# Transformer block: attention, conv feed-forward, bidirectional gated linear attention, MLP

A Trainium2 kernel in Tile, and a series of changes to it. Each change is traced through the code, then its result is given.

The kernel keeps activations transposed in hi and lo, a rounded F32R part and its residual, and forms most weight products from three matmuls per chunk that accumulate in one PSUM group. attention_phase handles 16 heads in pairs: merge interleaves the attention stream with value, query and key projections and the modulation products, and outputs of pairs 0 to 6 pass through ydram before split_y puts them into hi and lo. mixed then runs the output projection with residual and layer norm beside context, which builds the initial states of the gated linear attention. A convolutional feed-forward, the two-direction scan and an MLP follow. The scheduler orders all engines from the traced accesses, and a tile's slot is reused only after every access to the earlier tile.

## The inputs

The reference program's inputs, by name, type and shape:

~~~text
x: float32 [1, 1024, 1024]
w_in: float32 [1, 1024, 3080]
b_forget: float32 [1, 8]
rel_bias: float32 [1, 8, 257]
w_out: float32 [1, 1024, 1024]
ln1_g: float32 [1, 1024]
ln1_b: float32 [1, 1024]
w_up: float32 [1, 1024, 5632]
conv_w: float32 [1, 3, 5632]
conv_b: float32 [1, 5632]
w_down: float32 [1, 2816, 1024]
ln2_g: float32 [1, 1024]
ln2_b: float32 [1, 1024]
c_2: float32 [1, 1024]
ctx_2: float32 [1, 256, 1024]
c_ctx_2: float32 [1024]
ada_w_2: float32 [1, 1024, 6144]
ada_b_2: float32 [1, 6144]
norm1_g_2: float32 [1, 1024]
norm2_g_2: float32 [1, 1024]
mlp_w1_2: float32 [1, 1024, 4096]
mlp_w2_2: float32 [1, 4096, 1024]
gla_w_in_2: float32 [1, 1024, 3072]
gla_w_a1_2: float32 [1, 2, 1024, 16]
gla_w_a2_2: float32 [1, 2, 16, 512]
gla_b_a_2: float32 [1, 2, 512]
gla_g_head_2: float32 [1, 4, 256]
gla_w_o_2: float32 [1, 1024, 1024]
mlstm_w_up_2: float32 [0, 1024, 4096]
mlstm_conv_w_2: float32 [0, 4, 2048]
mlstm_conv_b_2: float32 [0, 2048]
mlstm_w_qkv_2: float32 [0, 3, 512, 4, 4]
mlstm_w_gate_2: float32 [0, 2, 6144, 8]
mlstm_b_gate_2: float32 [0, 2, 8]
mlstm_g_norm_2: float32 [0, 4, 512]
mlstm_skip_2: float32 [0, 2048]
mlstm_w_down_2: float32 [0, 2048, 1024]
pool_w_2: float32 [0, 4, 256, 256]
pool_b_2: float32 [0, 4, 256]
pool_scale_2: float32 [0, 1024]
final_g_2: float32 [1024]
~~~

## The kernel

This version passes the check below. Parts that the changes do not touch are left out, as marked.

~~~python
from collections import deque
from contextlib import ExitStack
import numpy as np
import concourse.bass as bass
import concourse.tile as tile
from concourse import mybir
from concourse.masks import make_identity
F32 = mybir.dt.float32
F32R = mybir.dt.float32r
BF16 = mybir.dt.bfloat16
AF = mybir.ActivationFunctionType
ALU = mybir.AluOpType
PSUM = bass.MemoryType.PSUM
P = 128
D = 1024
T = 1024
NT = T // P
KD = D // P
BIG = 3.0e38
LN_EPS = 1e-5
EPS = 1e-6
ALPHA = 2.0 ** 0.25
DFF = 2816
NCH = DFF // P
NMLP = 4096 // P
LAG = 1
AHEAD = 3
CTXSHARE = 60000
CTXL = 256
HV = 256
QSC = 128.0 ** -0.5
TAU = 16.0
def drain(gen):
    for _ in gen:
        pass
def merge(gens):
    live = [[g, float(total), 0.0] for g, total in gens]
    while live:
        s = min(live, key=lambda e: e[2] / e[1])
        try:
            s[2] += next(s[0]) or 1.0
        except StopIteration:
            live.remove(s)
def build(tc, I, out, dbg=None, stop=None):
    nc = tc.nc
    PE, ACT, DVE, POOL, SP = nc.tensor, nc.scalar, nc.vector, nc.gpsimd, nc.sync
    ctx = ExitStack()
    def pool(stack, name, bufs, **kw):
        return stack.enter_context(tc.tile_pool(name=name, bufs=bufs, **kw))
# ... lines 50 to 53 left out
    banks = {}
    def set_banks(st, n, plan):
        banks.clear()
        for tag, (width, bufs, uses) in plan.items():
            pl = pool(st, f"ps{n}{tag}", bufs, space=PSUM)
            for u in uses.split():
                banks[u] = (pl, tag, 512 * width)
    def acc(use, n=512):
        pl, tag, width = banks[use]
        return pl.tile([P, width], F32, tag=tag, name=use)[:, 0:n]
    ident = const.tile([P, P], F32, name="ident")
    ones = const.tile([P, 1], F32, name="ones")
    mhalf = const.tile([P, 1], F32, name="mhalf")
    POOL.memset(mhalf, -0.5)
    hi = actp.tile([P, KD, T], F32R, name="act_hi")
    lo = actp.tile([P, KD, T], F32R, name="act_lo")
    def split(raw, h, l, scale=None):
        if scale is None:
            ACT.copy(h, raw)
            DVE.tensor_tensor(out=l, in0=raw, in1=h, op=ALU.subtract)
        else:
            ACT.activation(h, raw, AF.Identity, scale=scale)
            DVE.scalar_tensor_tensor(out=l, in0=raw, scalar=scale, in1=h, op0=ALU.mult, op1=ALU.subtract)
    def wlist(name):
        a = I[name]
        n = int(np.prod(a.shape[:-2]))
        if len(a.shape) == 4:
            a = a.rearrange("a b p n -> (a b) p n")
        return [a[i] for i in range(n)]
    def w_get(ap):
        n = ap.shape[-1]
        r = rawp.tile([P, n], F32, tag="raw", name="raw")
        SP.dma_start(out=r, in_=ap)
        h = wp.tile([P, n], F32R, tag="wh", name="wh")
        l = wp.tile([P, n], F32R, tag="wl", name="wl")
        split(r, h, l)
        return h, l
    def mm3(o, ah, al, bh, bl, first, last):
        PE.matmul(out=o, lhsT=ah, rhs=bh, start=first, stop=False)
        PE.matmul(out=o, lhsT=ah, rhs=bl, start=False, stop=False)
        PE.matmul(out=o, lhsT=al, rhs=bh, start=False, stop=last)
    vec = {n: const.tile([P, 8], F32, name=f"v_{n}") for n in ("gs1", "sh1", "gsc", "shc", "gs2", "sh2")}
    ng = const.tile([P, 2, 8], F32, name="ng")
    adab = const.tile([P, 6, 8], F32, name="adab")
    ghead = const.tile([P, 8], F32, name="ghead")
    cs = const.tile([P, 16], F32, name="cs")
    convc = const.tile([P, 2 * NCH, 4], F32, name="convc")
    SP.dma_start(out=convc, in_=I["conv"])
    SP.dma_start(out=ng, in_=I["norms"])
    SP.dma_start(out=adab, in_=I["ada_b_p"])
    SP.dma_start(out=ghead, in_=I["ghead"])
    SP.dma_start(out=cs, in_=I["cs"])
    m2d = tc.dram_tile([P, D], F32, name="m2d")
    m5d = tc.dram_tile([P, D], F32, name="m5d")
    def ada(v, c0, n, ar, ac):
        accs = [ac.tile([P, n], F32, tag="acc", name="ada_acc")]
        if v < 2:
            accs.append(ac.tile([P, n], F32, tag="acc2", name="ada_acc2"))
        for k in range(KD):
            w = ar.tile([P, n], F32, tag="w", name="ada_w")
            SP.dma_start(out=w, in_=I["ada_w"][2 * v + c0 // 512, k][:, c0 % 512:c0 % 512 + n])
            for i, a in enumerate(accs):
                s = cs[:, 8 * i + k:8 * i + k + 1]
                if k == 0:
                    (POOL if v < 2 else DVE).tensor_scalar(out=a, in0=w, scalar1=s, scalar2=0.0, op0=ALU.mult, op1=ALU.add)
                elif v < 2:
                    x = ac.tile([P, n], F32, tag="prod", name="ada_prod", bufs=2)
                    POOL.tensor_scalar(out=x, in0=w, scalar1=s, scalar2=0.0, op0=ALU.mult, op1=ALU.add)
                    POOL.tensor_tensor(out=a, in0=a, in1=x, op=ALU.add)
                else:
                    DVE.scalar_tensor_tensor(out=a, in0=w, scalar=s, in1=a, op0=ALU.mult, op1=ALU.add)
            yield 1
        if v in (2, 5):
            psum = acc("ada", n)
            PE.matmul(out=psum, lhsT=ones.to_broadcast([P, P]), rhs=accs[0], start=True, stop=True)
            o = ac.tile([P, n], F32, tag="acc2", name="ada_o")
            cols = slice(c0, c0 + n)
            SP.dma_start(out=o, in_=I["ada_b"][v:v + 1, cols].to_broadcast([P, n]))
            DVE.tensor_tensor(out=o, in0=o, in1=psum, op=ALU.add)
            SP.dma_start(out=(m2d if v == 2 else m5d)[:, cols], in_=o)
        else:
            hs = slice(c0 // P, (c0 + n) // P)
            for i, a in enumerate(accs):
                psum = acc("ada", n // P)
                for j in range(n // P):
                    PE.matmul(out=psum[:, j:j + 1], lhsT=a[:, j * P:j * P + P], rhs=ones, start=True, stop=True)
                d = vec[{0: ("sh1", "shc"), 1: ("gs1", "gsc"), 3: ("sh2",), 4: ("gs2",)}[v][i]][:, hs]
                DVE.tensor_tensor(out=d, in0=psum, in1=adab[:, v, hs], op=ALU.add)
                if v in (1, 4):
                    DVE.scalar_tensor_tensor(out=d, in0=d, scalar=1.0, in1=ng[:, 0 if v == 1 else 1, hs], op0=ALU.add, op1=ALU.mult)
        yield 1
    ydram = [tc.dram_tile([P, T], F32, name=f"ydram{p}") for p in range(8 if stop == "attn" else 7)]
    def attention_phase():
        st = ExitStack()
        set_banks(st, "a", {"S": (1, 2, "S"), "tp": (1, 3, "ptp ada"), "mm": (1, 2, "proj"), "y": (1, 1, "y")})
        vp = pool(st, "vp", 1)
        ptp = pool(st, "pt", 3)
        bp = pool(st, "bp", 2)
        qkp = pool(st, "qk", 2)
        pp = pool(st, "pp", 5)
        sm = pool(st, "sm", 4)
        f1 = pool(st, "f1", 1)
        ar = pool(st, "ar0", 2)
        Wqk, Wv = wlist("wqk"), wlist("wv")
        Wv0 = wlist("wv0")
        pair = {}
        V = [None] * NT
        def q_out(p, half, psum):
            X0, X1 = pair[p][:2]
            c = slice(half * 512, half * 512 + 512)
            a, b = slice(0, 64), slice(64, 128)
            ACT.activation(X0[a, c], psum[a], AF.Copy, scale=-0.125)
            ACT.activation(X1[b, c], psum[b], AF.Copy, scale=-0.125)
            DVE.scalar_tensor_tensor(out=X0[b, c], in0=psum[a], scalar=-0.125, in1=X0[a, c], op0=ALU.mult, op1=ALU.subtract)
            DVE.scalar_tensor_tensor(out=X1[a, c], in0=psum[b], scalar=-0.125, in1=X1[b, c], op0=ALU.mult, op1=ALU.subtract)
        def k_out(p, half, psum):
            Y0, Y1, Dk = pair[p][2:]
            c = slice(half * 512, half * 512 + 512)
            a, b = slice(0, 64), slice(64, 128)
            ACT.copy(Dk[:, c], psum)
            ACT.copy(Y0[b, c], psum[a])
            ACT.copy(Y1[a, c], psum[b])
            DVE.tensor_tensor(out=Y0[a, c], in0=psum[a], in1=Dk[a, c], op=ALU.subtract)
            DVE.tensor_tensor(out=Y1[b, c], in0=psum[b], in1=Dk[b, c], op=ALU.subtract)
        def alloc_pair(p):
            pair[p] = [qkp.tile([P, T], F32R, tag=n, name=n) for n in ("X0", "X1", "Y0", "Y1", "Dk")]
# ... lines 180 to 192 left out
        zt = f1.tile([P, NT * 8], F32, name="zt")
        def v_proj(g):
            w2 = [w_get(Wv0[i] if g == 0 else Wv[2 * g - 2 + i]) for i in range(2)]
            n = 264 if g == 0 else 256
            for t in range(NT):
                tc_ = slice(t * P, t * P + P)
                psum = acc("proj", n)
                for k in range(KD):
                    wh, wl = w2[k // 4]
                    kc = slice((k % 4) * n, (k % 4) * n + n)
                    PE.matmul(out=psum, lhsT=hi[:, k, tc_], rhs=wh[:, kc], start=(k == 0), stop=False)
                    PE.matmul(out=psum, lhsT=hi[:, k, tc_], rhs=wl[:, kc], start=False, stop=False)
                    PE.matmul(out=psum, lhsT=lo[:, k, tc_], rhs=wh[:, kc], start=False, stop=(k == KD - 1))
                v = vp.tile([P, 4, 2, 64], F32R, tag=f"v{t}", name=f"v{t}")
                V[t] = v
                pv = psum[:, 0:256].rearrange("p (h d) -> p h d", h=4)
                ACT.copy(v[:, :, 0, :], pv)
                DVE.tensor_tensor(out=v[:, :, 1, :], in0=pv, in1=v[:, :, 0, :], op=ALU.subtract)
                if g == 0:
                    ACT.copy(zt[:, t * 8:t * 8 + 8], psum[:, 256:264])
                yield 2600
        alloc_pair(0)
        (qh, ql), (kh, kl) = w_get(Wqk[0]), w_get(Wqk[1])
        pq, pk = [acc("proj") for _ in range(2)], [acc("ptp") for _ in range(2)]
        for k in range(KD):
            r = pp.tile([P, T], F32, tag="P", name="xraw")
            SP.dma_start(out=r, in_=I["xT"][k])
            split(r, hi[:, k, :], lo[:, k, :])
            kc = slice(k * P, k * P + P)
            for half in range(2):
                c = slice(half * 512, half * 512 + 512)
                mm3(pq[half], qh[:, kc], ql[:, kc], hi[:, k, c], lo[:, k, c], k == 0, k == KD - 1)
                mm3(pk[half], kh[:, kc], kl[:, kc], hi[:, k, c], lo[:, k, c], k == 0, k == KD - 1)
        identb = f1.tile([P, P], BF16, name="identb")
        maskb = f1.tile([P, P], BF16, name="maskb")
        make_identity(nc, ident)
        DVE.tensor_copy(out=identb, in_=ident)
        POOL.memset(maskb, 0.0)
        POOL.affine_select(out=maskb, in_=maskb, pattern=[[-1, P]], compare_op=ALU.is_ge, fill=BIG, base=0, channel_multiplier=1)
        POOL.memset(ones, 1.0)
        sel8 = f1.tile([64, 8], F32R, name="sel8")
        selt = f1.tile([64, 8], F32, name="selt")
# ... lines 235 to 237 left out
        bf = f1.tile([8, 1], F32, name="bf")
# ... lines 239 to 242 left out
        cums = f1.tile([64, T], F32R, name="cums")
        def forget_sums():
            fa = pp.tile([P, T], F32, tag="P", name="fa")[0:8]
            fb = pp.tile([P, T], F32, tag="P", name="fb")[0:8]
            POOL.memset(cums.bitcast(F32), 0.0)
            for half in range(2):
                c = slice(half * 512, half * 512 + 512)
# ... lines 250 to 255 left out
                DVE.tensor_scalar(out=fb[:, c], in0=z8, scalar1=bf, scalar2=0.0, op0=ALU.add, op1=ALU.min)
            ACT.activation(fa, fa, AF.Exp, scale=-1.0)
            ACT.activation(fa, fa, AF.Ln, bias=1.0)
            DVE.tensor_tensor(out=fb, in0=fb, in1=fa, op=ALU.subtract)
            DVE.tensor_tensor_scan(out=fa, data0=ones[0:8].to_broadcast([8, T]), data1=fb, initial=0.0, op0=ALU.mult, op1=ALU.add)
            ACT.copy(cums[0:8], fa)
            DVE.tensor_tensor(out=cums[32:40], in0=fa, in1=cums[0:8], op=ALU.subtract)
        bias = {}
        def make_bias(h):
            bt = bp.tile([P, T], F32, tag="bias", name="bias")
            if h >= 8:
                for half in range(2):
                    c = slice(half * 512, half * 512 + 512)
                    psum = acc("S")
                    PE.matmul(out=psum, lhsT=sel8[:, h - 8:h - 7].to_broadcast([64, P]), rhs=cums[:, c], start=True, stop=True)
                    ACT.copy(bt[:, c], psum)
            else:
                SP.dma_start(out=bt[:, 0:640], in_=I["relb"][h])
                POOL.tensor_scalar(out=bt[:, 0:640], in0=bt[:, 0:640], scalar1=-1.0, scalar2=None, op0=ALU.mult)
                POOL.memset(bt[0:64, 576:640], BIG)
                POOL.memset(bt[64:128, 0:64], BIG)
            bias[h] = bt
        Pt = {}
        yacc = {}
        def keys(h, t):
            return 0 if h >= 8 else max(0, t - 4)
        def stage_qk(h, j, i):
            t = 2 * j + i
            X0, X1, Y0, Y1, Dk = pair[h // 2]
            X, Y = (X0, Y0) if h % 2 == 0 else (X1, Y1)
            rows = slice(0, 64) if h % 2 == 0 else slice(64, 128)
            k0 = keys(h, t)
            W = (t + 1 - k0) * P
            tq = slice(t * P, t * P + P)
            Pm = pp.tile([P, T], F32, tag="P", name="P")
            mx = sm.tile([P, 4], F32, tag="mx", name="mx", bufs=8)
            b0 = 0 if h >= 8 else 640 - W
            cuts = [0, W] if W <= 512 else [0, P * ((W // P + 1) // 2), W]
            for n, (c0, c1) in enumerate(zip(cuts, cuts[1:])):
                S = acc("S", c1 - c0)
# ... lines 296 to 324 left out
        def stage_t(h, j, gran):
# ... lines 326 to 332 left out
            ph = ptp.tile([P, 512], F32R, tag="ph", name="ph")
            pl = ptp.tile([P, 512], F32R, tag="pl", name="pl")
# ... lines 335 to 337 left out
        def stage_pv(h, j, gran, pt, first, last):
            if first:
                yacc[h, j] = acc("y", 256)
            yps = yacc[h, j]
            cur, used = gran
            for n, (kb, qs, off) in enumerate(cur):
                lhsT = V[kb][:, h % 4].rearrange("p a d -> p (a d)")
                w = P * len(qs)
                o = yps[:, qs[0] * P:qs[0] * P + w]
                for m, part in enumerate(pt):
                    PE.matmul(out=o, lhsT=lhsT, rhs=part[:, off:off + w], start=(first and n == 0 and m == 0),
                              stop=(last and n == len(cur) - 1 and m == 1))
        def stage_y(h, j):
# ... lines 351 to 353 left out
            tmp = sm.tile([64, 256], F32, tag="ytmp", name="ytmp", bufs=2)
            ACT.copy(tmp, yps[64:128])
            y = sm.tile([P, 256], F32, tag="ysum", name="ysum", bufs=2)
            DVE.tensor_tensor(out=y[rows], in0=yps[0:64], in1=tmp, op=ALU.add)
            if p < 7 or stop == "attn":
                SP.dma_start(out=ydram[p][rows, c], in_=y[rows])
            else:
                kk = (p + 4) % 8
                split(y[rows], hi[rows, kk, c], lo[rows, kk, c])
        vdone = [0]
        feed = [iter(())]
        def need_v(n):
            while vdone[0] < n:
                next(feed[0])
        pend = deque()
        pvdone = [0]
        def pv_next():
            cur, g, pt, first, last = pend.popleft()
            need_v(8 * (cur[0] // 4) + 2 * cur[1] + 2)
            stage_pv(*cur, g, pt, first, last)
            if last:
                stage_y(*cur)
                pvdone[0] += 1
        units = [(h, j) for h in range(16) for j in range(4)]
        issued = [0]
        def ahead(n):
            while issued[0] < min(n, 2 * len(units)):
                (h, j), i = units[issued[0] // 2], issued[0] % 2
                if i == 0 and j == 0:
                    if h % 2 == 0 and h:
                        yield -1
                    make_bias(h)
                stage_qk(h, j, i)
                issued[0] += 1
                yield 75 * (2 * j + 1)
        def attn():
            for n, cur in enumerate(units):
                yield from ahead(2 * n + AHEAD + 1)
# ... lines 392 to 404 left out
        def attn_cost(p):
            return sum(900 * len(items(h, j)) + 150 * (2 * j + 1) for h in (2 * p, 2 * p + 1) for j in range(4)) + 450 * LAG
        stream = attn()
        def until_pair():
            for c in stream:
                if c < 0:
                    return
                yield c
        def projections(p):
# ... lines 414 to 421 left out
            if p < 7:
                yield from qk_proj(p + 1)
        def modulation():
            ACT.activation(cs, cs, AF.Silu)
            for v in range(2):
                for c in range(0, D, 256):
                    yield from ada(v, c, 256, ar, f1)
        mod = modulation()
        def some(gen, n):
            for _ in range(n):
                try:
                    yield next(gen)
                except StopIteration:
                    return
        def split_y(p):
            y = rawp.tile([P, T], F32, tag="raw", name="yl")
            SP.dma_start(out=y, in_=ydram[p])
            kk = (p + 4) % 8
            split(y, hi[:, kk, :], lo[:, kk, :])
        def split_ys(p):
            if p == 7 and stop != "attn":
                for i in range(7):
                    while pvdone[0] < 8 * i + 8:
                        yield 1
                    split_y(i)
                    yield 1
        for p in range(8):
            feed[0] = projections(p)
            merge([(some(mod, 13), 13), (until_pair(), attn_cost(p)), (feed[0], 20801 * ((p % 2 == 0) + (p < 7)) + 1), (split_ys(p), 6)])
        return st
    st = attention_phase()
    if stop == "attn":
        for p in range(8):
            r = rawp.tile([P, T], F32, tag="raw", name="raw")
            SP.dma_start(out=r, in_=ydram[p])
            SP.dma_start(out=dbg["y"][(p + 4) % 8], in_=r)
        st.close()
        ctx.close()
        return
    st.close()
    resp = pool(ctx, "res", 1)
    res = [resp.tile([P, D], F32, name=f"res{t}") for t in range(NT)]
    small = pool(ctx, "small", 4)
    x2d = [tc.dram_tile([P, D], F32, name=f"x2d{t}") for t in range(NT)]
    hd = [tc.dram_tile([P, D], F32, name=f"hd{t}") for t in range(NT)]
    s0d = tc.dram_tile([8, P, HV], F32, name="s0d")
    def toks(t):
        return slice(t * P, t * P + P)
    def rstd_of(v, eps, scale=1.0):
        t = small.tile([P, 2], F32, tag="rstd", name="rstd")
        DVE.tensor_scalar(out=t[:, 0:1], in0=v, scalar1=scale, scalar2=eps, op0=ALU.mult, op1=ALU.add)
        POOL.tensor_tensor(out=t[:, 1:2], in0=t[:, 0:1], in1=mhalf, op=ALU.pow)
        return t[:, 1:2]
    def sums():
        return small.tile([P, 6], F32, tag="mv", name="mv")
    def layer_norm(r, mv, g, b, junk):
        DVE.tensor_scalar(out=mv[:, 2:3], in0=mv[:, 0:1], scalar1=mv[:, 1:2], scalar2=-1.0 / D, op0=ALU.add, op1=ALU.mult)
        ACT.activation(junk, r, AF.Square, bias=mv[:, 2:3], accum_out=mv[:, 3:4])
        rs = rstd_of(mv[:, 3:4], LN_EPS, 1.0 / D)
        POOL.tensor_scalar(out=r, in0=r, scalar1=mv[:, 2:3], scalar2=rs, op0=ALU.add, op1=ALU.mult)
        DVE.tensor_tensor(out=r, in0=r, in1=g, op=ALU.mult)
        DVE.tensor_tensor(out=r, in0=r, in1=b, op=ALU.add)
    def add_sum(o, a, b, s):
        DVE.tensor_tensor_reduce(out=o, in0=a, in1=b, scale=1.0, scalar=0.0, op0=ALU.add, op1=ALU.add, accum_out=s)
    def rms_of(r, junk, eps=EPS, n=D):
        ss = small.tile([P, 1], F32, tag="ss", name="ss")
        ACT.activation(junk, r, AF.Square, accum_out=ss)
        return rstd_of(ss, eps, 1.0 / n)
    def transposed(src, t, hi_t=None, lo_t=None, full=None, scale=None, shift=None, use="xtp"):
        hi_t = hi if hi_t is None else hi_t
        lo_t = lo if lo_t is None else lo_t
        for b in range(2):
            tp = acc(use)
            for j in range(4):
                k = 4 * b + j
                PE.transpose(out=tp[:, j * P:j * P + P], in_=src[:, k * P:k * P + P], identity=ident)
            o = tp.rearrange("p (k t) -> p k t", k=4)
            if full is not None:
                for j in range(4):
                    k = 4 * b + j
                    ACT.activation(full[:, k, :], tp[:, j * P:j * P + P], AF.Identity, bias=shift[:, k:k + 1], scale=scale[:, k:k + 1])
                o = full[:, 4 * b:4 * b + 4, :]
            h = hi_t[:, 4 * b:4 * b + 4, toks(t)]
            if full is None:
                ACT.copy(h, o)
            else:
                POOL.tensor_scalar(out=h, in0=o, scalar1=1.0, scalar2=0.0, op0=ALU.mult, op1=ALU.add)
            DVE.tensor_tensor(out=lo_t[:, 4 * b:4 * b + 4, toks(t)], in0=o, in1=h, op=ALU.subtract)
    def bcast(dst, name, row=0):
        a = I[name]
        SP.dma_start(out=dst, in_=a[row:row + 1, :].to_broadcast([P, D]))
    def square_product(wname, wo, done, scale=None):
        W = I[wname]
        for half in range(2):
            ws = []
            for k in range(KD):
                r = rawp.tile([P, 512], F32, tag="raw", name="raw")
                SP.dma_start(out=r, in_=W[k, half])
                h = wo.tile([P, 512], F32R, tag="h", name="woh")
                l = wo.tile([P, 512], F32R, tag="l", name="wol")
                split(r, h, l, None if scale is None else scale[:, k:k + 1])
                ws.append((h, l))
            for t in range(NT):
                psum = acc("sq")
                for k in range(KD):
                    mm3(psum, hi[:, k, toks(t)], lo[:, k, toks(t)], *ws[k], k == 0, k == KD - 1)
                done(t, half, psum)
                yield 5200
    gc = gt = ge = gv = gs = gS = None
    a2s = ba = None
    Wg, Wgv, Wgr = wlist("g_qk"), wlist("g_v"), wlist("g_r")
    Wgv0 = wlist("g_v0")
    def gate_weights():
        nonlocal a2s, ba
        a2s = gc.tile([96, 2, 512], F32R, name="a2s")
        ba = gc.tile([P, 8], F32, name="ba")
        SP.dma_start(out=ba, in_=I["b_a"])
        r2 = rawp.tile([96, 2, 512], F32, tag="raw", name="a2raw")
        for i in range(3):
            SP.dma_start(out=r2[32 * i:32 * i + 32], in_=I["a2"])
        ACT.copy(a2s, r2)
        DVE.tensor_tensor(out=a2s[32:64], in0=r2[32:64], in1=a2s[32:64], op=ALU.subtract)
    def low_rank(hs, ht, c0, n):
        c = slice(c0, c0 + n)
        psum = acc("hps", n)[0:32]
        for t in range(n // P):
            PE.transpose(out=psum[:, toks(t)], in_=ht[c0 // P + t], identity=ident)
        ACT.copy(hs[0:32, c], psum)
        ACT.copy(hs[32:64, c], psum)
        DVE.tensor_tensor(out=hs[64:96, c], in0=psum, in1=hs[0:32, c], op=ALU.subtract)
    def gates(hs, h, c0, n, e, with_q):
        m = n // P
        ts = slice(c0 // P, c0 // P + m)
        t12, eq, ek = [], [], []
        for d in range(2):
            b = ba[:, 4 * d + h:4 * d + h + 1]
            z = acc("z", n)
            PE.matmul(out=z, lhsT=a2s[:, d, h * P:h * P + P], rhs=hs[:, c0:c0 + n], start=True, stop=True)
            t1 = gt.tile([P, n], F32, tag="t1", name="t1")
            t2 = gt.tile([P, n], F32, tag="t2", name="t2")
            ACT.activation(t1, z, AF.Abs, bias=b)
            ACT.activation(t1, t1, AF.Exp, scale=-1.0)
            DVE.tensor_scalar(out=t2, in0=z, scalar1=b, scalar2=0.0, op0=ALU.add, op1=ALU.min)
            t12.append((t1, t2))
        for t1, t2 in t12:
            ACT.activation(t1, t1, AF.Ln, bias=1.0)
        for d, (t1, t2) in enumerate(t12):
            DVE.tensor_tensor(out=t2, in0=t2, in1=t1, op=ALU.subtract)
            for t in range(m):
                DVE.tensor_tensor_scan(out=t1[:, toks(t)], data0=ones.to_broadcast([P, P]), data1=t2[:, toks(t)], initial=0.0, op0=ALU.mult, op1=ALU.add)
            t3 = t1.rearrange("p (t s) -> p t s", s=P)
            DVE.tensor_copy(out=e[d][:, 2, ts], in_=t3[:, :, 63])
            DVE.tensor_tensor(out=e[d][:, 3, ts], in0=t3[:, :, 127], in1=e[d][:, 2, ts], op=ALU.subtract)
            ACT.activation(e[d][:, 0:2, ts], e[d][:, 2:4, ts], AF.Exp, scale=1.0 / TAU)
            DVE.tensor_tensor(out=t3, in0=t3, in1=e[d][:, 2, ts].unsqueeze(2).to_broadcast([P, m, P]), op=ALU.subtract)
            if d == 1:
                DVE.tensor_tensor(out=t1, in0=t2, in1=t1, op=ALU.subtract)
            if with_q:
                q = ge.tile([P, n], F32, tag="q", name="eq")
                ACT.activation(q, t1, AF.Exp, scale=1.0 / TAU)
                eq.append(q)
            k = ge.tile([P, n], F32, tag="k", name="ek")
            ACT.activation(k, t1, AF.Exp, scale=-1.0 / TAU)
            ek.append(k)
        return eq, ek
    def tile_factors(e, nt):
        for d in range(2):
            if d == 0:
                DVE.tensor_tensor(out=e[d][:, 2, 0:nt - 1], in0=e[d][:, 0, 1:nt], in1=e[d][:, 1, 0:nt - 1], op=ALU.mult)
            else:
                DVE.tensor_tensor(out=e[d][:, 2, 1:nt], in0=e[d][:, 0, 1:nt], in1=e[d][:, 1, 0:nt - 1], op=ALU.mult)
    def decays():
        return [gs.tile([P, 4, NT], F32, tag=f"e{d}", name="e") for d in range(2)]
    def feature_product(w, ah, al, N):
        wh, wl = w_get(w)
        for c0 in range(0, N, 512):
            c = slice(c0, min(N, c0 + 512))
            psum = acc("fp", c.stop - c0)
            for k in range(KD):
                kc = slice(k * P, k * P + P)
                mm3(psum, wh[:, kc], wl[:, kc], ah[:, k, c], al[:, k, c], k == 0, k == KD - 1)
            yield c0 // 512, psum
    def token_product(w2, ah, al, nt, n=HV):
        w2 = [w_get(w) for w in w2]
        for t in range(nt):
            psum = acc("tokp", n)
            for k in range(KD):
                wh, wl = w2[k // 4]
                kc = slice((k % 4) * n, (k % 4) * n + n)
                PE.matmul(out=psum, lhsT=ah[:, k, toks(t)], rhs=wh[:, kc], start=(k == 0), stop=False)
                PE.matmul(out=psum, lhsT=ah[:, k, toks(t)], rhs=wl[:, kc], start=False, stop=False)
                PE.matmul(out=psum, lhsT=al[:, k, toks(t)], rhs=wh[:, kc], start=False, stop=(k == KD - 1))
            yield t, psum
    def k_tokens(kts, bufs=None):
        n = len(kts) * P
        tp = acc("ktp", n)
        for i, kt in enumerate(kts):
            PE.transpose(out=tp[:, toks(i)], in_=kt, identity=ident)
        k = gs.tile([P, n], F32, tag="ktok", name="ktok", bufs=bufs)
        ACT.copy(k, tp)
        return k
    def context(st):
# ... lines 624 to 627 left out
        ch = gc.tile([P, KD, CTXL], F32R, name="ctx_h")
        cl = gc.tile([P, KD, CTXL], F32R, name="ctx_l")
        hs = gc.tile([96, CTXL], F32R, name="ctx_hs")
        for t in range(2):
            x, f = res[6], res[7]
            SP.dma_start(out=x, in_=I["ctx"][toks(t), :])
            rs = rms_of(x, f)
            ACT.activation(x, x, AF.Identity, scale=rs)
            transposed(x, t, ch, cl, f.rearrange("p (k t) -> p k t", k=KD), vec["gsc"], vec["shc"], use="ctp")
            yield 900
        ht = [gc.tile([P, 32], F32, name=f"ctx_ht{t}") for t in range(2)]
        def decay(h):
            e = decays()
            _, ek = gates(hs, h, 0, CTXL, e, False)
            tile_factors(e, 2)
            return e, ek
        def states(h, ek, v, e):
            kts = []
            for d in range(2):
                a = d
                fin = e[d][:, 1, 1:2] if d == 0 else e[d][:, 0, 0:1]
                step = e[d][:, 2, 0:1] if d == 0 else e[d][:, 2, 1:2]
                DVE.tensor_scalar(out=ek[d], in0=ek[d], scalar1=fin, scalar2=None, op0=ALU.mult)
                DVE.tensor_scalar(out=ek[d][:, toks(a)], in0=ek[d][:, toks(a)], scalar1=step, scalar2=None, op0=ALU.mult)
                kts += [ek[d][:, toks(t)] for t in range(2)]
            k = k_tokens(kts, 1)
            yield 500
            psum = acc("dS", 2 * HV)
            for d in range(2):
                for t in range(2):
                    PE.matmul(out=psum[:, d * HV:d * HV + HV], lhsT=k[:, toks(2 * d + t)], rhs=v[t], start=(t == 0), stop=(t == 1))
            for d in range(2):
                s = gt.tile([P, HV], F32, tag="t1", name="S0")
                ACT.copy(s, psum[:, d * HV:d * HV + HV])
                SP.dma_start(out=s0d[2 * h + d], in_=s)
            yield 1700
        for h in range(4):
            v = []
            def values():
                for t, psum in token_product(Wgv[2 * h:2 * h + 2] if h else Wgv0, ch, cl, 2, HV if h else HV + 32):
                    v.append(gv.tile([P, HV], F32, tag="v", name="vctx"))
                    ACT.copy(v[t], psum[:, 0:HV])
                    if h == 0:
                        ACT.copy(ht[t], psum[:, HV:HV + 32])
                    yield 2600
            if h == 0:
                yield from values()
                low_rank(hs, ht, 0, CTXL)
                ahead = decay(0)
            else:
                yield from values()
            e, ek = ahead
            if h < 3:
                ahead = decay(h + 1)
            yield 300
            for _, psum in feature_product(Wg[2 * h + 1], ch, cl, CTXL):
                for d in range(2):
                    DVE.tensor_tensor(out=ek[d], in0=psum, in1=ek[d], op=ALU.mult)
                yield 2600
            yield from states(h, ek, v, e)
    def mixed():
        st = ExitStack()
        set_banks(st, "m", {"tp": (1, 2, "xtp"), "sq": (1, 3, "sq"), "c": (1, 2, "z hps fp tokp"), "ct": (1, 1, "ctp ktp dS")})
        wo = pool(st, "wo", 8)
        aux = pool(st, "aux", 1)
        aux2 = pool(st, "aux2", 2)
        g, b = aux.tile([P, D], F32, name="ln1g"), aux.tile([P, D], F32, name="ln1b")
        bcast(g, "ln1_g")
        bcast(b, "ln1_b")
        junk = aux.tile([P, D], BF16, name="junk")
        mv = {}
        def done(t, half, psum):
            c = slice(half * 512, half * 512 + 512)
            x = aux2.tile([P, 512], F32, tag="x", name="xres")
            SP.dma_start(out=x, in_=I["x"][toks(t), c])
            POOL.tensor_scalar(out=x, in0=x, scalar1=ALPHA, scalar2=0.0, op0=ALU.mult, op1=ALU.add)
            if half == 0:
                mv[t] = aux.tile([P, 6], F32, name=f"mv{t}")
            add_sum(res[t][:, c], psum, x, mv[t][:, half:half + 1])
            if half == 1:
                layer_norm(res[t], mv[t], g, b, junk)
                transposed(res[t], t)
        merge([(square_product("w_out", wo, done), 83200), (context(st), CTXSHARE)])
        st.close()
    mixed()
    def dump_res(key):
        for t in range(NT):
            SP.dma_start(out=dbg[key][toks(t), :], in_=res[t])
        ctx.close()
    if stop == "x1":
        return dump_res("x1")
    def up(w, name):
        wh, wl = w_get(w)
        psum = acc("up", T)
        for half in range(2):
            c = slice(half * 512, half * 512 + 512)
            for k in range(KD):
                kc = slice(k * P, k * P + P)
                mm3(psum[:, c], wh[:, kc], wl[:, kc], hi[:, k, c], lo[:, k, c], k == 0, k == KD - 1)
        return psum
    def down(chs, g, wds, wdr, wdp, evac, tile_outer):
        def load(ch, half):
            r = wdr.tile([P, 512], F32, tag="r", name="wdraw")
            SP.dma_start(out=r, in_=wds[2 * ch + half])
            h = wdp.tile([P, 512], F32R, tag="h", name="wdh")
            l = wdp.tile([P, 512], F32R, tag="l", name="wdl")
            split(r, h, l)
            return h, l
        def one(t, half, ws):
            psum = acc("down")
            for n, ch in enumerate(chs):
                gh, gl = g[ch]
                mm3(psum, gh[:, toks(t)], gl[:, toks(t)], *ws[n], n == 0, n == len(chs) - 1)
            evac(t, half, psum)
# ... lines 742 to 753 left out
    def ffn():
# ... lines 755 to 765 left out
        def conv(psum, i, tag):
            o = cp.tile([P, T], F32, tag=tag, name="conv")
            c = convc[:, i, :]
            ACT.activation(o, psum, AF.Identity, scale=c[:, 2:3], bias=c[:, 3:4])
            DVE.scalar_tensor_tensor(out=o[:, 1:T], in0=psum[:, 0:T - 1], scalar=c[:, 1:2], in1=o[:, 1:T], op0=ALU.mult, op1=ALU.add)
            DVE.scalar_tensor_tensor(out=o[:, 2:T], in0=psum[:, 0:T - 2], scalar=c[:, 0:1], in1=o[:, 2:T], op0=ALU.mult, op1=ALU.add)
            return o
# ... lines 773 to 789 left out
        def norm2(t):
            if not gb:
                gb.extend(gp.tile([P, D], F32, tag=c, name=f"ln2{c}") for c in ("gh", "gl"))
                bcast(gb[0], "ln2_g")
                bcast(gb[1], "ln2_b")
                junk.append(wdr.tile([P, D], BF16, tag="r", name="junk"))
            layer_norm(res[t], mv[t], *gb, junk[0])
            if stop != "x2":
                SP.dma_start(out=x2d[t], in_=res[t])
        def norm1(t):
            xn = cp.tile([P, D], F32, tag="cg", name="xn")
            rs = rms_of(res[t], junk[0])
            POOL.tensor_scalar(out=xn, in0=res[t], scalar1=rs, scalar2=0.0, op0=ALU.mult, op1=ALU.add)
            full = cp.tile([P, KD, P], F32, tag="cv", name="full")
            transposed(xn, t, full=full, scale=vec["gs1"], shift=vec["sh1"])
        def first_values():
            for t, psum in token_product(Wgv0, hi, lo, NT, HV + 32):
                ACT.copy(v0[t], psum[:, 0:HV])
                ACT.copy(ht[t], psum[:, HV:HV + 32])
                yield
        def modulation():
            for v in range(2, 6):
                for c in range(0, D, 256):
                    yield from ada(v, c, 256, ar, ac)
        mod = modulation()
        def gated(ch):
            for _ in range(7):
                next(mod, None)
            cv = conv(up(Wu[2 * ch], "uv"), 2 * ch, "cv")
            cg = conv(up(Wu[2 * ch + 1], "ug"), 2 * ch + 1, "cg")
            ACT.activation(cg, cg, AF.Gelu_apprx_tanh)
            DVE.tensor_tensor(out=cv, in0=cv, in1=cg, op=ALU.mult)
            return cv
        def halved(cv):
            o = gp.tile([P, T], F32R, tag="gh", name="gh"), gp.tile([P, T], F32R, tag="gl", name="gl")
            split(cv, *o)
            return o
# ... lines 827 to 860 left out
    mask2 = gc.tile([P, 2, P], F32, name="mask2")
# ... lines 862 to 864 left out
    hs = gc.tile([96, T], F32R, name="hs")
    head = {}
    def prepare(h):
        G = [([], [], e) for e in decays()]
# ... lines 869 to 884 left out
        for t, psum in token_product(Wgv[2 * h:2 * h + 2], hi, lo, NT) if h else ():
            v.append(gv.tile([P, HV], F32, tag="v", name="v"))
            ACT.copy(v[t], psum)
        head[h] = G, v
    def tile_of(parts, t):
        return parts[t // 4][:, toks(t % 4)]
    def scan(h):
        G, v = head.pop(h)
        S0 = []
        for d in range(2):
            s = gS.tile([P, HV], F32, tag="Sf" if d == 0 else "S", name="Sin", bufs=2 if d == 0 else None)
# ... lines 896 to 901 left out
        def k_tok(d, t):
            if (d, t // 4) not in kt:
                kt[d, t // 4] = k_tokens([G[d][1][t // 4][:, toks(i)] for i in range(4)])
            return kt[d, t // 4][:, toks(t % 4)]
        def step(d, t, s, tag):
            f = G[d][2][:, 2, t:t + 1]
            n = gS.tile([P, HV], F32, tag=tag, name="Snew", bufs=2 if d == 0 else None)
            ACT.activation(n, s, AF.Identity, scale=f)
            psum = acc("dS", HV)
            PE.matmul(out=psum, lhsT=k_tok(d, t), rhs=v[t], start=True, stop=True)
            DVE.scalar_tensor_tensor(out=n, in0=psum, scalar=f, in1=n, op0=ALU.mult, op1=ALU.add)
            return n
# ... lines 914 to 917 left out
        for t in range(NT):
# ... lines 919 to 921 left out
            am = gs.tile([P, 2, P], F32, tag="am", name="am")
            DVE.tensor_tensor(out=am, in0=att.rearrange("p (d t) -> p d t", d=2), in1=mask2, op=ALU.mult)
            asum = gs.tile([P, P], F32, tag="asum", name="asum")
# ... lines 925 to 931 left out
            ss = small.tile([P, 1], F32, tag="ss", name="oss")
# ... lines 933 to 936 left out
    def gate_out(h):
        for t, psum in token_product(Wgr[2 * h:2 * h + 2], hi, lo, NT):
            s = gs.tile([P, HV], F32, tag="sil", name="sil")
            ACT.activation(s, psum, AF.Silu)
            dst = res[t][:, h * HV:h * HV + HV]
            DVE.tensor_tensor(out=dst, in0=dst, in1=s, op=ALU.mult)
# ... lines 943 to 950 left out
    def o_projection():
# ... lines 952 to 958 left out
        m = aux.tile([P, D], F32, name="m2b")
        SP.dma_start(out=m, in_=m2d)
        def done(t, half, psum):
            c = slice(half * 512, half * 512 + 512)
            r = res[t]
            x = aux2.tile([P, 512], F32, tag="x", name="x2res")
            SP.dma_start(out=x, in_=x2d[t][:, c])
            DVE.tensor_tensor(out=r[:, c], in0=psum, in1=m[:, c], op=ALU.mult)
            DVE.tensor_tensor(out=r[:, c], in0=r[:, c], in1=x, op=ALU.add)
            if half == 1:
                SP.dma_start(out=hd[t], in_=r)
                xn = aux2.tile([P, D], F32, tag="xn", name="xn2")
                full = aux2.tile([P, KD, P], F32, tag="full", name="full2")
                rs = rms_of(r, xn)
                POOL.tensor_scalar(out=xn, in0=r, scalar1=rs, scalar2=0.0, op0=ALU.mult, op1=ALU.add)
                transposed(xn, t, full=full, scale=vec["gs2"], shift=vec["sh2"])
# ... lines 975 to 979 left out
    def mlp():
# ... lines 981 to 989 left out
        m5 = fc.tile([P, D], F32, name="m5b")
        SP.dma_start(out=m5, in_=m5d)
        fg = fc.tile([P, D], F32, name="fg")
        bcast(fg, "final_g")
        def evac(n):
            def f(t, half, psum):
# ... lines 996 to 1001 left out
                if n == len(groups) - 1 and half == 1:
                    r = res[t]
                    h = rp.tile([P, D], F32, tag="r", name="hres")
# ... lines 1005 to 1011 left out
        for n, chs in enumerate(groups):
            g = {}
            for ch in chs:
                r = rp.tile([P, T], F32, tag="r", name="relu")
                ACT.activation(r, up(W1[ch], "u"), AF.Relu)
                ACT.activation(r, r, AF.Square)
                g[ch] = gp.tile([P, T], F32R, tag="gh", name="gh"), gp.tile([P, T], F32R, tag="gl", name="gl")
# ... lines 1019 to 1023 left out
def tiles_of(w, cols):
    a = w[:, cols]
    n = a.shape[1]
    return np.ascontiguousarray(a.reshape(KD, P, n).transpose(1, 0, 2).reshape(P, KD * n))
def halves(w, cols):
    a = w[:, cols]
    n = a.shape[1]
    return np.ascontiguousarray(a.reshape(2, 4, P, n).transpose(0, 2, 1, 3).reshape(2, P, 4 * n))
def by_part(v):
    return np.ascontiguousarray(v.reshape(8, P).T)
def cut(w):
    return np.ascontiguousarray(w.reshape(-1, P, 2, 512).transpose(0, 2, 1, 3))
# ... lines 1036 to 1084 left out
def kernel(**inputs):
# ... lines 1086 to 1090 left out
    for name, a in layout(inputs).items():
        a = np.ascontiguousarray(a)
        arrays[f"in_{name}"] = a
        aps[name] = nc.dram_tensor(f"in_{name}", a.shape, mybir.dt.from_np(a.dtype), kind="ExternalInput").ap()
    out = nc.dram_tensor("out_0", (T, D), F32, kind="ExternalOutput").ap()
# ... lines 1096 to 1100 left out
~~~

## The check

Each version is built for the chip and then run in the instruction-level simulator with its race detector on. The run must end, and the outputs must be finite and agree with the reference within bounds. A version can fail by a data race (a PSUM bank conflict among them), a semaphore race, a deadlock, NaN or inf, wrong values, a read of memory that it has not written, or a refusal by the build. The simulator fills memory that was never written with NaN and refuses most reads of bytes that still belong to an earlier tile. Tile gives a tile its slot at its first write; tiles of one tag take their slots in the order in which the code first writes them, while other ready work may be reordered; a deadlock over slots is found when the kernel is built.

## Change 1, to the kernel above

~~~diff
--- before.py
+++ after.py
@@ -142,7 +142,7 @@
                 if v in (1, 4):
                     DVE.scalar_tensor_tensor(out=d, in0=d, scalar=1.0, in1=ng[:, 0 if v == 1 else 1, hs], op0=ALU.add, op1=ALU.mult)
         yield 1
-    ydram = [tc.dram_tile([P, T], F32, name=f"ydram{p}") for p in range(8 if stop == "attn" else 7)]
+    ydram = [tc.dram_tile([P, T], F32, name=f"ydram{p}") for p in range(8 if stop == "attn" else 6)]
     def attention_phase():
         st = ExitStack()
         set_banks(st, "a", {"S": (1, 2, "S"), "tp": (1, 3, "ptp ada"), "mm": (1, 2, "proj"), "y": (1, 1, "y")})
@@ -355,7 +355,7 @@
             ACT.copy(tmp, yps[64:128])
             y = sm.tile([P, 256], F32, tag="ysum", name="ysum", bufs=2)
             DVE.tensor_tensor(out=y[rows], in0=yps[0:64], in1=tmp, op=ALU.add)
-            if p < 7 or stop == "attn":
+            if p < 6 or stop == "attn":
                 SP.dma_start(out=ydram[p][rows, c], in_=y[rows])
             else:
                 kk = (p + 4) % 8
@@ -440,9 +440,7 @@
             split(y, hi[:, kk, :], lo[:, kk, :])
         def split_ys(p):
             if p == 7 and stop != "attn":
-                for i in range(7):
-                    while pvdone[0] < 8 * i + 8:
-                        yield 1
+                for i in range(6):
                     split_y(i)
                     yield 1
         for p in range(8):
@@ -636,11 +634,7 @@
             transposed(x, t, ch, cl, f.rearrange("p (k t) -> p k t", k=KD), vec["gsc"], vec["shc"], use="ctp")
             yield 900
         ht = [gc.tile([P, 32], F32, name=f"ctx_ht{t}") for t in range(2)]
-        def decay(h):
-            e = decays()
-            _, ek = gates(hs, h, 0, CTXL, e, False)
-            tile_factors(e, 2)
-            return e, ek
+        todo = []
         def states(h, ek, v, e):
             kts = []
             for d in range(2):
@@ -673,18 +667,20 @@
             if h == 0:
                 yield from values()
                 low_rank(hs, ht, 0, CTXL)
-                ahead = decay(0)
-            else:
+            e = decays()
+            _, ek = gates(hs, h, 0, CTXL, e, False)
+            tile_factors(e, 2)
+            yield 300
+            if h:
                 yield from values()
-            e, ek = ahead
-            if h < 3:
-                ahead = decay(h + 1)
-            yield 300
             for _, psum in feature_product(Wg[2 * h + 1], ch, cl, CTXL):
                 for d in range(2):
                     DVE.tensor_tensor(out=ek[d], in0=psum, in1=ek[d], op=ALU.mult)
                 yield 2600
-            yield from states(h, ek, v, e)
+            for c in todo:
+                yield c
+            todo = states(h, ek, v, e)
+        yield from todo
     def mixed():
         st = ExitStack()
         set_banks(st, "m", {"tp": (1, 2, "xtp"), "sq": (1, 3, "sq"), "c": (1, 2, "z hps fp tokp"), "ct": (1, 1, "ctp ktp dS")})
~~~

Pair 6's output now goes from stage_y straight into hi and lo rather than through ydram, split_ys drops its pvdone wait, and context computes each head's gates in turn and defers its states by one head. Two things are to be checked: whether every projection read of hi[:, 2] and lo[:, 2] precedes stage_y's writes for pair 6, and whether v, ek and e keep their slots until the deferred states run.

With p = 6, kk = (6 + 4) % 8 = 2, so `split(y[rows], hi[rows, kk, c], lo[rows, kk, c])` overwrites chunk 2 while merge still runs the feed of projections(6). That feed ends in `yield from qk_proj(p + 1)`, pair 7's queries and keys, which contract all KD = 8 chunks. Its budget is 20801 * 2 + 1 = 41603, and v_proj uses 8 * 2600 = 20800 of it, so qk_proj(7) is the second half.

Head 14 starts at stage 112, and attn calls ahead with 2n + 4 and then, in the same unit, with 2n + 5, so until_pair() returns only at n = 54, six units past (12, 0). merge advances the smaller finished share, and need_v(26) pulls at most two v_proj steps out of turn for (12, 0). Its stage_y is therefore traced before qk_proj(7) ends, and the later reads of hi[:, 2] and lo[:, 2] get attention output.

In context, states binds its own v, ek and e, and a tile is released only after all its accessors. Heads 14 and 15 get finite but wrong queries and keys.

Verdict: it gives wrong values.

Result: the version gave wrong values.

~~~text
output 0 (1, 1024, 1024): relative error 2.242e-02 (under 2e-2 is asked for); farthest at (0, 244, 597): -17.44304847717285 for -21.149517059326172
~~~

## Change 2, to the kernel above

~~~diff
--- before.py
+++ after.py
@@ -673,13 +673,12 @@
             if h == 0:
                 yield from values()
                 low_rank(hs, ht, 0, CTXL)
-                ahead = decay(0)
-            else:
+            e = decays()
+            _, ek = gates(hs, h, 0, CTXL, e, False)
+            tile_factors(e, 2)
+            yield 300
+            if h:
                 yield from values()
-            e, ek = ahead
-            if h < 3:
-                ahead = decay(h + 1)
-            yield 300
             for _, psum in feature_product(Wg[2 * h + 1], ch, cl, CTXL):
                 for d in range(2):
                     DVE.tensor_tensor(out=ek[d], in0=psum, in1=ek[d], op=ALU.mult)
~~~

In context, each head's gates and tile_factors now run in that head's own turn, before values() for heads 1 to 3, instead of one head ahead through decay. Two things are to be checked: whether ek and e of head h stay live from gates through values() and feature_product to states, and whether states of head h - 1 frees the slots that gates of head h takes.

decays() takes one tile each under e0 and e1, and gates, called with with_q False, takes two "k" tiles for ek. feature_product's loop and the DVE.tensor_scalar lines of states update ek[d] in place, and the transposes in k_tokens read it last. e is last read as fin and step in states. A tile is released only when all its accessors are through, so the values() steps in between, which use gv tiles and "c" banks, cannot evict either. For h = 0, low_rank fills hs before gates reads it.

`yield from states(h, ek, v, e)` runs to its end before the loop reaches the next head. Every reader of head h - 1's e and ek, and the DMA out of its "t1" tiles S0, is therefore traced ahead of gates of head h, and none of them needs anything of head h. In the traced order, one head's two e and two ek tiles are done with before the next head's are written. The two z groups free their "c" banks after the Abs and min reads, so tokp and fp can follow.

Verdict: it passes the check.

Result: the version passed the check.

## Change 3, to the kernel above

~~~diff
--- before.py
+++ after.py
@@ -98,11 +98,6 @@
     ghead = const.tile([P, 8], F32, name="ghead")
     cs = const.tile([P, 16], F32, name="cs")
     convc = const.tile([P, 2 * NCH, 4], F32, name="convc")
-    SP.dma_start(out=convc, in_=I["conv"])
-    SP.dma_start(out=ng, in_=I["norms"])
-    SP.dma_start(out=adab, in_=I["ada_b_p"])
-    SP.dma_start(out=ghead, in_=I["ghead"])
-    SP.dma_start(out=cs, in_=I["cs"])
     m2d = tc.dram_tile([P, D], F32, name="m2d")
     m5d = tc.dram_tile([P, D], F32, name="m5d")
     def ada(v, c0, n, ar, ac):
@@ -145,13 +140,13 @@
     ydram = [tc.dram_tile([P, T], F32, name=f"ydram{p}") for p in range(8 if stop == "attn" else 7)]
     def attention_phase():
         st = ExitStack()
-        set_banks(st, "a", {"S": (1, 2, "S"), "tp": (1, 3, "ptp ada"), "mm": (1, 2, "proj"), "y": (1, 1, "y")})
+        set_banks(st, "a", {"S": (1, 2, "S"), "mm": (1, 2, "proj"), "tp": (1, 3, "ptp ada"), "y": (1, 1, "y")})
         vp = pool(st, "vp", 1)
         ptp = pool(st, "pt", 3)
+        sm = pool(st, "sm", 4)
+        qkp = pool(st, "qk", 2)
         bp = pool(st, "bp", 2)
-        qkp = pool(st, "qk", 2)
         pp = pool(st, "pp", 5)
-        sm = pool(st, "sm", 4)
         f1 = pool(st, "f1", 1)
         ar = pool(st, "ar0", 2)
         Wqk, Wv = wlist("wqk"), wlist("wv")
@@ -212,19 +207,38 @@
                     ACT.copy(zt[:, t * 8:t * 8 + 8], psum[:, 256:264])
                 yield 2600
         alloc_pair(0)
-        (qh, ql), (kh, kl) = w_get(Wqk[0]), w_get(Wqk[1])
         pq, pk = [acc("proj") for _ in range(2)], [acc("ptp") for _ in range(2)]
+        wqk = [[], []]
+        def weights(n, half):
+            r = rawp.tile([P, 512], F32, tag="raw", name="raw")
+            h, l = (vp.tile([P, 512], F32R, tag=f"v{4 * n + 2 * half + i}", name="w0") for i in range(2))
+            SP.dma_start(out=r, in_=Wqk[n][:, half * 512:half * 512 + 512])
+            split(r, h, l)
+            wqk[n].append((h, l))
+        weights(0, 0)
         for k in range(KD):
             r = pp.tile([P, T], F32, tag="P", name="xraw")
             SP.dma_start(out=r, in_=I["xT"][k])
-            split(r, hi[:, k, :], lo[:, k, :])
-            kc = slice(k * P, k * P + P)
+            if k == 0:
+                weights(1, 0)
+                for half in range(2):
+                    c = slice(half * 512, half * 512 + 512)
+                    split(r[:, c], hi[:, k, c], lo[:, k, c])
+            else:
+                split(r, hi[:, k, :], lo[:, k, :])
+            if k == 1:
+                weights(0, 1)
+                weights(1, 1)
+            (qh, ql), (kh, kl) = (w[k // 4] for w in wqk)
+            kc = slice(k % 4 * P, k % 4 * P + P)
             for half in range(2):
                 c = slice(half * 512, half * 512 + 512)
                 mm3(pq[half], qh[:, kc], ql[:, kc], hi[:, k, c], lo[:, k, c], k == 0, k == KD - 1)
                 mm3(pk[half], kh[:, kc], kl[:, kc], hi[:, k, c], lo[:, k, c], k == 0, k == KD - 1)
         identb = f1.tile([P, P], BF16, name="identb")
         maskb = f1.tile([P, P], BF16, name="maskb")
+        for t, n in ((cs, "cs"), (convc, "conv"), (ng, "norms"), (adab, "ada_b_p"), (ghead, "ghead")):
+            SP.dma_start(out=t, in_=I[n])
         make_identity(nc, ident)
         DVE.tensor_copy(out=identb, in_=ident)
         POOL.memset(maskb, 0.0)
@@ -271,7 +285,7 @@
                     ACT.copy(bt[:, c], psum)
             else:
                 SP.dma_start(out=bt[:, 0:640], in_=I["relb"][h])
-                POOL.tensor_scalar(out=bt[:, 0:640], in0=bt[:, 0:640], scalar1=-1.0, scalar2=None, op0=ALU.mult)
+                POOL.tensor_scalar(out=bt[:, 0:640], in0=bt[:, 0:640], scalar1=-1.0, scalar2=0.0, op0=ALU.mult, op1=ALU.add)
                 POOL.memset(bt[0:64, 576:640], BIG)
                 POOL.memset(bt[64:128, 0:64], BIG)
             bias[h] = bt
@@ -510,12 +524,12 @@
     def bcast(dst, name, row=0):
         a = I[name]
         SP.dma_start(out=dst, in_=a[row:row + 1, :].to_broadcast([P, D]))
-    def square_product(wname, wo, done, scale=None):
+    def square_product(wname, wo, done, scale=None, ks=range(KD)):
         W = I[wname]
         for half in range(2):
             ws = []
-            for k in range(KD):
-                r = rawp.tile([P, 512], F32, tag="raw", name="raw")
+            for k in ks:
+                r = wo.tile([P, 512], F32, tag="raw", name="woraw", bufs=2)
                 SP.dma_start(out=r, in_=W[k, half])
                 h = wo.tile([P, 512], F32R, tag="h", name="woh")
                 l = wo.tile([P, 512], F32R, tag="l", name="wol")
@@ -523,8 +537,8 @@
                 ws.append((h, l))
             for t in range(NT):
                 psum = acc("sq")
-                for k in range(KD):
-                    mm3(psum, hi[:, k, toks(t)], lo[:, k, toks(t)], *ws[k], k == 0, k == KD - 1)
+                for i, k in enumerate(ks):
+                    mm3(psum, hi[:, k, toks(t)], lo[:, k, toks(t)], *ws[i], i == 0, i == KD - 1)
                 done(t, half, psum)
                 yield 5200
     gc = gt = ge = gv = gs = gS = None
@@ -690,7 +704,6 @@
         set_banks(st, "m", {"tp": (1, 2, "xtp"), "sq": (1, 3, "sq"), "c": (1, 2, "z hps fp tokp"), "ct": (1, 1, "ctp ktp dS")})
         wo = pool(st, "wo", 8)
         aux = pool(st, "aux", 1)
-        aux2 = pool(st, "aux2", 2)
         g, b = aux.tile([P, D], F32, name="ln1g"), aux.tile([P, D], F32, name="ln1b")
         bcast(g, "ln1_g")
         bcast(b, "ln1_b")
@@ -698,16 +711,15 @@
         mv = {}
         def done(t, half, psum):
             c = slice(half * 512, half * 512 + 512)
-            x = aux2.tile([P, 512], F32, tag="x", name="xres")
-            SP.dma_start(out=x, in_=I["x"][toks(t), c])
-            POOL.tensor_scalar(out=x, in0=x, scalar1=ALPHA, scalar2=0.0, op0=ALU.mult, op1=ALU.add)
             if half == 0:
                 mv[t] = aux.tile([P, 6], F32, name=f"mv{t}")
-            add_sum(res[t][:, c], psum, x, mv[t][:, half:half + 1])
+                SP.dma_start(out=res[t], in_=I["x"][toks(t), :])
+                POOL.tensor_scalar(out=res[t], in0=res[t], scalar1=ALPHA, scalar2=0.0, op0=ALU.mult, op1=ALU.add)
+            add_sum(res[t][:, c], psum, res[t][:, c], mv[t][:, half:half + 1])
             if half == 1:
                 layer_norm(res[t], mv[t], g, b, junk)
                 transposed(res[t], t)
-        merge([(square_product("w_out", wo, done), 83200), (context(st), CTXSHARE)])
+        merge([(square_product("w_out", wo, done, ks=(4, 5, 6, 7, 0, 1, 2, 3)), 83200), (context(st), CTXSHARE)])
         st.close()
     mixed()
     def dump_res(key):
~~~

The change loads the first weights by halves into V's slots, moves the constant loads and pools, and makes mixed accumulate into res[t] with square_product taking its chunks in order ks. Two things are to be checked: whether context is done with res[6] and res[7] before done loads x there, and whether the w0 tiles' last matmul reads precede v_proj's first writes under tags v0 to v7.

context fills res[6] by DMA and res[7] through rms_of and transposed, in two passes that each end in `yield 900`. merge starts with square_product, whose step is 5200 of 83200, a share of 0.0625; a context pass is 900 of 60000, or 0.015. Both passes are traced before the second square step, and done(6, 0) is the seventh. Its DMA then waits for context's readers. Half 0 scales all of res[t], and half 1 adds into columns that still hold ALPHA times x. mm3 pairs chunk k = ks[i] with ws[i], the split of W[k, half].

The tags 4n + 2half + i give v0 to v7 once each, in a pool of one buffer, and w0 and V tiles are both 2048 bytes. Half 0 is last read at k = 3 and half 1 at k = 7. v_proj first runs in the later merge loop, so each write of V[t] waits for those matmuls, which wait on no V. The five constants are loaded before modulation, which reads cs, is stepped.

Verdict: it passes the check.

Result: the version passed the check.

## Change 4, to the kernel above

~~~diff
--- before.py
+++ after.py
@@ -212,13 +212,30 @@
                     ACT.copy(zt[:, t * 8:t * 8 + 8], psum[:, 256:264])
                 yield 2600
         alloc_pair(0)
-        (qh, ql), (kh, kl) = w_get(Wqk[0]), w_get(Wqk[1])
         pq, pk = [acc("proj") for _ in range(2)], [acc("ptp") for _ in range(2)]
+        wqk = [[], []]
+        def weights(n, half):
+            r = rawp.tile([P, 512], F32, tag="raw", name="raw")
+            h, l = (vp.tile([P, 512], F32R, tag=f"v{4 * n + 2 * half + i}", name="w0") for i in range(2))
+            SP.dma_start(out=r, in_=Wqk[n][:, half * 512:half * 512 + 512])
+            split(r, h, l)
+            wqk[n].append((h, l))
+        weights(0, 0)
         for k in range(KD):
             r = pp.tile([P, T], F32, tag="P", name="xraw")
             SP.dma_start(out=r, in_=I["xT"][k])
-            split(r, hi[:, k, :], lo[:, k, :])
-            kc = slice(k * P, k * P + P)
+            if k == 0:
+                weights(1, 0)
+                for half in range(2):
+                    c = slice(half * 512, half * 512 + 512)
+                    split(r[:, c], hi[:, k, c], lo[:, k, c])
+            else:
+                split(r, hi[:, k, :], lo[:, k, :])
+            if k == 1:
+                weights(0, 1)
+                weights(1, 1)
+            (qh, ql), (kh, kl) = (w[k // 4] for w in wqk)
+            kc = slice(k % 4 * P, k % 4 * P + P)
             for half in range(2):
                 c = slice(half * 512, half * 512 + 512)
                 mm3(pq[half], qh[:, kc], ql[:, kc], hi[:, k, c], lo[:, k, c], k == 0, k == KD - 1)
~~~

The first query and key weights are now loaded in halves into w0 tiles under the tags v0 to v7 of vp, and the first x chunk is split by halves. Two things are to be checked: whether w[k // 4] with kc names the loaded weight columns of chunk k for every k, and whether the matmuls are done with each w0 tile before v_proj writes V[t] in its slot.

weights(n, half) loads columns half * 512 to half * 512 + 512 of Wqk[n] and appends the split pair to wqk[n]. For chunk k, w[k // 4] is half k // 4, and kc starts at (k % 4) * 128; the source column is 512 * (k // 4) + 128 * (k % 4) = 128k, where chunk k lies. weights(0, 0) and weights(1, 0) are traced before the matmuls of k = 0, and weights(0, 1) and weights(1, 1) at k = 1, three chunks before k = 4 needs them. Splitting r by 512 columns at k = 0 still covers all of hi[:, 0, :] and lo[:, 0, :].

The index 4 * n + 2 * half + i takes each value 0 to 7 once, so no w0 tile waits for another's slot. A w0 tile holds 512 F32R values, 2048 bytes, and so does a V tile of 4 * 2 * 64. vp has one buffer per tag, so v_proj's first write under v{t} waits for the release of w0, which follows its last matmul at k = 3 or k = 7. Those matmuls are traced before v_proj starts and read no V.

Verdict: it passes the check.

Result: the version passed the check.

## Change 5, on top of change 3

~~~diff
--- before.py
+++ after.py
@@ -466,9 +466,10 @@
     st = attention_phase()
     if stop == "attn":
         for p in range(8):
-            r = rawp.tile([P, T], F32, tag="raw", name="raw")
-            SP.dma_start(out=r, in_=ydram[p])
-            SP.dma_start(out=dbg["y"][(p + 4) % 8], in_=r)
+            for c in (slice(0, 512), slice(512, T)):
+                r = rawp.tile([P, 512], F32, tag="raw", name="raw")
+                SP.dma_start(out=r, in_=ydram[p][:, c])
+                SP.dma_start(out=dbg["y"][(p + 4) % 8][:, c], in_=r)
         st.close()
         ctx.close()
         return
@@ -550,11 +551,12 @@
         a2s = gc.tile([96, 2, 512], F32R, name="a2s")
         ba = gc.tile([P, 8], F32, name="ba")
         SP.dma_start(out=ba, in_=I["b_a"])
-        r2 = rawp.tile([96, 2, 512], F32, tag="raw", name="a2raw")
-        for i in range(3):
-            SP.dma_start(out=r2[32 * i:32 * i + 32], in_=I["a2"])
-        ACT.copy(a2s, r2)
-        DVE.tensor_tensor(out=a2s[32:64], in0=r2[32:64], in1=a2s[32:64], op=ALU.subtract)
+        for d in range(2):
+            r = rawp.tile([96, 512], F32, tag="raw", name="a2raw")
+            for i in range(3):
+                SP.dma_start(out=r[32 * i:32 * i + 32], in_=I["a2"][:, d, :])
+            ACT.copy(a2s[:, d, :], r)
+            DVE.tensor_tensor(out=a2s[32:64, d, :], in0=r[32:64], in1=a2s[32:64, d, :], op=ALU.subtract)
     def low_rank(hs, ht, c0, n):
         c = slice(c0, c0 + n)
         psum = acc("hps", n)[0:32]
~~~

The debug copy of ydram and the load of a2 in gate_weights now go through raw tiles of 512 columns, one half or one direction d at a time. Two things are to be checked: whether a2s[:, d, :] ends with the rounded rows and the rows 32:64 residual of I["a2"][:, d, :], and whether each raw slot is reused only after the reads of its earlier tile.

a2s is [96, 2, 512]. For each d, three DMAs place I["a2"][:, d, :], 32 rows of 512, at rows 0, 32 and 64 of r. `ACT.copy(a2s[:, d, :], r)` rounds all 96 rows, and the DVE subtract then replaces rows 32:64 by r[32:64] minus the rounded a2s[32:64, d, :]. Rows 0:32 and 64:96 stay rounded, and the two passes write disjoint columns of a2s. These are the rows that hs pairs with: rounded, rounded, residual. Both SBUF inputs of the subtract start at partition 32.

Each pass calls rawp.tile anew under "raw", so r of d = 1 is a different tile from r of d = 0. The readers of r are the ACT copy and the DVE subtract, and the release waits for both, so a later first write into that slot follows them. Neither reader waits for the next raw tile, so no circle of slots arises. In the debug copy, each half's load into r precedes the store from r, which is its only reader, and columns 0:512 and 512:T cover the row.

Verdict: it passes the check.

Result: the version passed the check.

## Change 6, on top of change 3

~~~diff
--- before.py
+++ after.py
@@ -537,8 +537,8 @@
                 ws.append((h, l))
             for t in range(NT):
                 psum = acc("sq")
-                for i, k in enumerate(ks):
-                    mm3(psum, hi[:, k, toks(t)], lo[:, k, toks(t)], *ws[i], i == 0, i == KD - 1)
+                for k in range(KD):
+                    mm3(psum, hi[:, k, toks(t)], lo[:, k, toks(t)], *ws[k], k == 0, k == KD - 1)
                 done(t, half, psum)
                 yield 5200
     gc = gt = ge = gv = gs = gS = None
~~~

The matmul loop of square_product now runs k over range(KD) and indexes hi, lo and ws by k, while the weights are still loaded in the order ks. Two things are to be checked: whether ws[k] holds the split of W[k, half] for every ks that a caller passes, and whether the k == 0 and k == KD - 1 flags open and close each psum accumulation group.

mixed calls square_product with ks=(4, 5, 6, 7, 0, 1, 2, 3), and `ws.append((h, l))` runs inside `for k in ks`. So ws[0] to ws[3] hold the splits of W[4, half] to W[7, half], and ws[4] to ws[7] those of W[0, half] to W[3, half]. The new loop takes hi[:, k] and lo[:, k] with *ws[k], which is W[(k + 4) % 8, half]. No k from 0 to 7 satisfies (k + 4) % 8 = k, so all eight chunks meet another chunk's weights. Only the default range(KD) makes ws[k] the split of W[k, half].

The flags are in order: mm3 issues three matmuls per chunk, start is set on the first of the 24 and stop on the last, and every weight tile has been written. Nothing is unwritten, raced or blocked. psum ends as the sum over k of chunk k times W[(k + 4) % 8], done adds that sum to res[t] for every t and both halves, and layer_norm carries it on as finite, wrong values.

Verdict: it gives wrong values.

Result: the version gave wrong values.

~~~text
output 0 (1, 1024, 1024): relative error 4.483e-01 (under 2e-2 is asked for); farthest at (0, 5, 734): 34.22758865356445 for -18.97139549255371
~~~
